# A change to a kernel

A Trainium2 kernel in raw Bass. Each change is traced through the code before it is run; then its result is given, and at the end why.

## The inputs

From the reference program:

~~~python
D_MODEL = 1024
BATCH = 1
SEQ = 1024
DEPTH = 1
D_MIX = D_MODEL
D_POOL = D_MIX // 2
POOL_WINDOWS = (2, 4, 8, 16)
N_POOL_GROUPS = len(POOL_WINDOWS)
POOL_GROUP = D_POOL // N_POOL_GROUPS
HEAD_DIM = 64
D_ATTN = D_MIX - D_POOL
N_HEADS = D_ATTN // HEAD_DIM
N_KV_HEADS = 2
GQA_GROUP = N_HEADS // N_KV_HEADS
D_KV = N_KV_HEADS * HEAD_DIM
WINDOW = 128
BLOCK = 128
IN_WIDTHS = (D_POOL, D_POOL, D_ATTN, D_KV, D_KV, D_ATTN)
D_IN = sum(IN_WIDTHS)
EPS = 1e-6
NEG_INF = -1e30
CHUNK = 64
Q_BLOCK = 128
H_FOX = 8
H_CHK = 8
W_FOX = H_FOX * HEAD_DIM
W_CHK = H_CHK * HEAD_DIM
LEFT_CHUNKS = 8
MAX_REL = 128
N_REL = 2 * MAX_REL + 1
N_BRANCH = 2
D_FF = 4 * D_MODEL
NEG = -1e30
N_IN = 3 * W_FOX + H_FOX + 3 * W_CHK + N_BRANCH * D_MODEL
SPLITS = tuple(np.cumsum([W_FOX, W_FOX, W_FOX, H_FOX, W_CHK, W_CHK, W_CHK]).tolist())
_drawn_inputs = setup_inputs
def setup_inputs(seed=0):
    out = dict(first_inputs(seed))
    for name, value in second_inputs(seed + 1).items():
        if name != "x":
            out[name + "_2"] = value
    return out
def setup_inputs(seed=0):
    import zlib
    import numpy as np
    out = dict(_drawn_inputs(seed))
    spreads = {}
    factors = {'attn_sinks': 5.432,
     'norm1_2': 8.0,
     'rel_bias_2': 3.264,
     'norm2_2': 3.597,
     'final_norm_2': 2.673}
    for name, (base, spread) in spreads.items():
        noise = np.random.default_rng([zlib.crc32(name.encode()), seed]).standard_normal(out[name].shape)
        drawn = base * np.exp(spread * noise) if base else spread * noise
        out[name] = __import__('jax').numpy.asarray(drawn.astype(out[name].dtype))
    for name, factor in factors.items():
        out[name] = (out[name] * factor).astype(out[name].dtype)
    return out
~~~

## The kernel

This version passes the check below. Parts that the changes do not touch are left out, as marked.

~~~python
import concourse.bass as bass
from concourse import mybir
from contextlib import ExitStack
F32 = mybir.dt.float32
F32R = mybir.dt.float32r
ALU = mybir.AluOpType
ACT = mybir.ActivationFunctionType
EPS = 1e-6
NEG = -1e30
BIG = 3.0e38
H = 512
ROUNDS = 6
# ... lines 13 to 17 left out
        self.stream, self.value, self.cost, self.emit, self.after = stream, value, cost, emit, after
        self.begin = self.done = self.behind = None
        self.shared = isinstance(cost, Shared)
        self.urgency = stream.urgency
class Stream:
    def __init__(self, plan, engine, name, urgency, unit=1, slack=0):
        self.engine, self.name, self.urgency, self.unit = engine, name, urgency, unit
        self.slack = slack
        self.steps = []
# ... lines 27 to 39 left out
class Plan:
# ... lines 41 to 43 left out
    def merge(self):
        steps = [s for st in self.streams for s in st.steps]
# ... lines 46 to 56 left out
        users = {}
# ... lines 58 to 70 left out
    def forward(self, ranked):
        queues = {e: [] for e in ("tensor", "vector", "scalar", "gpsimd", "sync")}
        free = dict.fromkeys(queues, 0.0)
        by = {e: [s for s in self.streams if s.engine == e] for e in queues}
        at = {s.name: 0 for s in self.streams}
# ... lines 76 to 131 left out
class Ring:
    def __init__(self, n):
        self.n, self.next, self.users = n, 0, [[] for _ in range(n)]
    def take(self):
        i = self.next % self.n
        self.next += 1
        old, self.users[i] = self.users[i], []
        return i, old
    def free(self, i, *steps):
        self.users[i] = [s for s in steps if s is not None]
# ... lines 142 to 145 left out
def act(n):
    return 95 + 0.83 * n
def dve_shared(n):
    return Shared(75 + 1.04 * n)
# ... lines 150 to 155 left out
def two_block_kernel(nc, xt, w1, wo1, w2, wfa, wba, wbb, wo2, wup, wdn, poolw, vec, alibi, relb,
# ... lines 157 to 159 left out
    oad = nc.dram_tensor("oa_scratch", (4, 128, 1024), F32, kind="Internal").ap()
    obd = nc.dram_tensor("ob_scratch", (4, 128, 1024), F32, kind="Internal").ap()
    gd = nc.dram_tensor("gate_scratch", (16, 128, 1024), F32, kind="Internal").ap()
    cd = nc.dram_tensor("c_scratch", (64, 128), F32, kind="Internal").ap()
    x2d = nc.dram_tensor("x2_scratch", (2, 128, 8, H), F32, kind="Internal").ap()
    fd = nc.dram_tensor("f_scratch", (7, 128, 14, H), F32, kind="Internal").ap()
    fsd = nc.dram_tensor("fs_scratch", (2, 128, 4, H), F32, kind="Internal").ap()
    with ExitStack() as scope:
# ... lines 168 to 185 left out
        cst = sb(scope, "cst", [128, 256])
# ... lines 187 to 190 left out
        Hh, Hl = named["Hh"], named["Hl"]
        Wh = sb(scope, "Wh", [128, 2, 1024], F32R)
        Wl = sb(scope, "Wl", [128, 2, 1024], F32R)
        Wr = sb(scope, "Wr", [128, 3, 1024])
# ... lines 195 to 208 left out
        vt = sb(scope, "vt", [128, H])
# ... lines 210 to 225 left out
        tg = sb(scope, "tg", [128, 2, H])
        T = named
        xa, C, y, xb, xe = T["xa"], T["C"], T["y"], T["xb"], T["xe"]
        acc, hb = T["acc"], T["hb"]
        def ps(name):
            return scope.enter_context(nc.psum_tensor(name, [128, H], F32))
        S = [ps("S%d" % i) for i in range(2)]
        TB = [ps("T%d" % i) for i in range(2)]
        PV = ps("PV")
        DB = [ps("D%d" % i) for i in range(3)] + S
# ... lines 236 to 238 left out
        pe_norm = Stream(P, "tensor", "pe_norm", 0)
# ... lines 240 to 250 left out
        a_ev = Stream(P, "scalar", "act_evac", 3)
        a_w = Stream(P, "scalar", "act_weights", 5)
# ... lines 253 to 261 left out
        v_w = Stream(P, "vector", "dve_weights", 5)
# ... lines 263 to 265 left out
        d_w = [Stream(P, "sync", "dma_w%d" % i, 2, 16) for i in range(3)]
        d_x = [Stream(P, "sync", "dma_x%d" % i, 1, 16) for i in range(8)]
# ... lines 268 to 271 left out
        def dma(stream, dst, src, kb, *after):
            return stream(kb * 1024 / 360.0, lambda e: e.dma_start(dst, src), *after)
        def once(name, dst, src, kb, *after, urgency=1):
            return dma(Stream(P, "sync", name, urgency, 16), dst, src, kb, *after)
        raw_ring, w_ring = Ring(3), Ring(2)
        on_pool = [False]
        def split(src, dst_hi, dst_lo, waits, *loads_after, rows=1):
            r, old = raw_ring.take()
            dst = Wr[:, r, :] if rows == 1 else Wr[:, r, :].rearrange("p (n c) -> p n c", n=rows)
            ld = dma(d_w[r], dst, src, 512, old, *loads_after)
            hi = a_w(act(1024), lambda e: e.copy(dst_hi, Wr[:, r, :]), ld, waits)
            sub = g_w if on_pool[0] else v_w
            lo = sub(pool2(1024) if on_pool[0] else dve_shared(1024), lambda e: e.tensor_tensor(
                dst_lo, Wr[:, r, :], dst_hi.bitcast(F32), ALU.subtract), hi, waits)
            raw_ring.free(r, hi, lo)
            return hi, lo
        def weights(src, rows=1):
# ... lines 289 to 291 left out
        def mm_group(out_ap, terms, waits, cost):
            n = len(terms)
            last = None
            for i in range(0, n, 4):
                part = terms[i:i + 4]
# ... lines 297 to 301 left out
                last = pe(cost * len(part), emit, waits if i == 0 else None, need)
            return last
        def product(wslot, hi, lo, kcount, koff, mh, ml, ready, n=H):
            d, old = d_ring.take()
            wh = lambda k: Wh[:, wslot, (koff + k) * 128:(koff + k + 1) * 128]
            wl = lambda k: Wl[:, wslot, (koff + k) * 128:(koff + k + 1) * 128]
# ... lines 308 to 326 left out
        def run_jobs(order, evac, keep=()):
            for src, key, halves in order:
                job = kept.pop(key) if key in kept else weights(src)
                if key in keep:
                    kept[key] = job
                for half in halves:
                    d, t = proj(job, half)
                    w_ring.free(job[0], t)
                    for x in later:
                        x[0] -= 1
                    while later and later[0][0] <= 0:
                        later.pop(0)[1]()
                    f = evac(key, half, d, t)
                    if f:
                        later.append(list(f))
        def split_to(hi_ap, lo_ap, src, n, waits, after, pool_lo):
            hi = a_norm(act(n), lambda e: e.copy(hi_ap, src), after, waits)
            lo = (g_w if pool_lo else v_nlo)(pool2(n) if pool_lo else dve_shared(n), lambda e: e.tensor_tensor(
                lo_ap, src, hi_ap.bitcast(F32), ALU.subtract), hi, after)
            return hi, lo
        c_ld = once("dma_cst", cst[:, :], consts[:, 0:256], 128, urgency=0)
# ... lines 348 to 354 stand in the diff
        vt_free = [warm]
        s_ring.free(0, warm)
        mhalf = g_n(300, lambda e: e.memset(sm[:, 12:16], -0.5))
# ... lines 358 to 367 left out
        def squares(half, k, src, ready, cs=every, add=None):
            part, x, n = acc[:, half, cs], src[:, half, k, cs], cs.stop - cs.start
            if k == 0:
                s = a_sq(act(n), lambda e: e.activation(part, x, ACT.Square), ready, acc_free[half])
            else:
                i, old = hb_ring.take()
                s = a_sq(act(n), lambda e: e.activation(hb[:, i, cs], x, ACT.Square), ready, old)
                s = (add or v_sq)((pool2 if add else dve_shared)(n), lambda e: e.tensor_tensor(
                    part, part, hb[:, i, cs], ALU.add), s, acc_free[half])
                hb_ring.free(i, s)
            acc_free[half] = [s]
        def rstd(half, cs=every, bank=PV, old=None, extra=None, alone=None):
# ... lines 380 to 405 left out
        def to_h(half, k, src, gcol, rs, waits):
# ... lines 407 to 410 left out
            hi = a_norm(act(H), lambda e: e.copy(Hh[:, half, k, :], hb[:, i, :]), a, waits)
            lo = v_nlo(dve_shared(H), lambda e: e.tensor_tensor(Hl[:, half, k, :], hb[:, i, :],
                                                          Hh[:, half, k, :].bitcast(F32), ALU.subtract), hi, waits)
# ... lines 414 to 417 left out
        xl = [[None] * 4 for _ in range(2)]
        d_x[0].urgency = 0
        for i in range(3):
            d_w[i].urgency = 2 * i + 1
# ... lines 422 to 432 stand in the diff
        v_x = [Stream(P, "vector", "dve_x%d" % i, 4 * i) for i in range(2)]
        hb_ring = Ring(2)
        for half in range(2):
# ... lines 436 to 445 stand in the diff
            rs = rstd(half)
            rsb_ready[half] = a_norm(act(H), lambda e, half=half: e.copy(rsb[:, half, :], PV[:, :]), rs)
            pv_ring.free(0, rsb_ready[half])
        norm1_end = [lo] + rsb_ready
        v_sq.urgency = 0
        hb_ring = Ring(4)
        def scaled(half, d, t):
            return v_ev(dve(H), lambda e: e.tensor_tensor(DB[d][:, :], DB[d][:, :], rsb[:, half, :], ALU.mult), t,
# ... lines 454 to 456 left out
        def q_evac(QQ, half, d, t, waits):
            cs, bank = cols(half), DB[d]
            h0 = a_ev(act(H), lambda e: e.activation(QQ(0)[0:64, cs], bank[0:64, :], ACT.Copy, scale=0.125), t, waits)
# ... lines 460 to 466 left out
        def k_evac(K, kset, half, d, t, waits):
            cs, bank = cols(half), DB[d]
            r = [slice(0, 64), slice(64, 128)]
            for h in range(2):
                hi = a_ev(act(H), lambda e, h=h: e.copy(K[r[h], h, 0, cs], bank[r[h], :]), t, waits)
            ends = [hi]
            for h in range(2):
# ... lines 474 to 476 left out
                ends.append(dma(d_k[kset][half][h], K[r[1 - h], h, :, cs].bitcast(F32), K[r[h], h, :, cs].bitcast(F32),
                                256, lo, waits))
            d_ring.free(d, lo)
            return ends
        def v_copy(d, t, scale=None):
# ... lines 482 to 488 left out
        def v_evac(V, half, ready, waits):
            d, old = d_ring.take()
            def tr(e):
                for b in range(4):
                    m = e.transpose(DB[d][:, b * 128:b * 128 + 128], vt[:, b * 128:b * 128 + 128], ident)
                return m
# ... lines 495 to 498 left out
            hi = a_ev(act(H), lambda e: e.copy(dst[:, :, :, 0:64], src), t, waits)
            lo = v_ev(dve(H), lambda e: e.tensor_tensor(dst[:, :, :, 64:128], src,
                                                        dst[:, :, :, 0:64].bitcast(F32), ALU.subtract), hi, waits)
# ... lines 502 to 549 left out
        def swa_back(row):
# ... lines 551 to 556 left out
            def tr(e):
                for kb in kbs:
                    for hh in range(2):
                        m = e.transpose(TB[ti][:, kb * 256 + hh * 128:kb * 256 + hh * 128 + 128],
                                        SPs[:, pi, hh, kb * 128:kb * 128 + 128], ident)
                return m
# ... lines 563 to 570 left out
            _, pvold = pv_ring.take()
# ... lines 572 to 593 left out
        tg_ring = Ring(2)
# ... lines 595 to 605 left out
        def ev1(key, half, d, t):
# ... lines 607 to 626 left out
            elif kind == "u":
# ... lines 628 to 647 left out
                waits = [last, pb_free[half], attn1_end[-1]]
                if half == 0:
                    m = v_ev(90, lambda e: e.tensor_tensor(pt[:, 0:16], src[:, 16:32], rcp[:, g, :], ALU.mult), waits, rc_ld)
# ... lines 651 to 653 left out
                else:
                    f = v_ev(dve_shared(H), lambda e: e.scalar_tensor_tensor(
                        pt, src[:, 16:528], 1.0 / w, uu[:, 16:528], ALU.mult, ALU.subtract), waits)
# ... lines 657 to 675 left out
        both = [0, 1]
        first = ((12, ("k", 0)), (8, ("q", 0)), (13, ("v", 0)), (9, ("q", 1)))
        places = ((QQs[:, 2, 0, :], QQs[:, 2, 1, :]), (T["W4"][:, 0, :], T["W4"][:, 1, :]),
                  (Wh[:, 0, :], Wl[:, 0, :]), (Wh[:, 1, :], Wl[:, 1, :]))
        def together(half, *jobs):
            banks_ = [d_ring.take() for _ in jobs]
            for ks in ((0,), (1,), (2, 3), (4, 5), (6, 7)):
                for (wh, wl, hi, lo, key), (d, old) in zip(jobs, banks_):
                    for n, (W, X, wr) in enumerate(((wh, Hh, hi), (wh, Hl, hi), (wl, Hh, lo))):
                        def emit(e, ks=ks, n=n, W=W, X=X, d=d):
                            for j in ks:
                                m = e.matmul(DB[d][:, :], W[:, j * 128:j * 128 + 128], X[:, half, j, :],
# ... lines 688 to 690 left out
            h_users[half] = t
            for (wh, wl, hi, lo, key), (d, old) in zip(jobs, banks_):
                f = ev1(key, half, d, t)
# ... lines 694 to 723 stand in the diff
            d_w[i].urgency = 2
        on_pool[0] = True
        d_ring.n = 5
        d_ring.users += [list(s_ring.users[i]) for i in range(2)]
        together(0, resident[0], resident[1])
        together(0, resident[2])
# ... lines 730 to 737 stand in the diff
        for i in range(4):
            spr.users[i] = [st1["freed"]]
        w_ring.free(0, together(1, resident[2]))
        w_ring.free(1, together(1, resident[3]))
# ... lines 742 to 756 left out
        on_pool[0] = False
# ... lines 758 to 764 left out
        for half in range(2):
# ... lines 766 to 769 left out
        for half in range(2):
# ... lines 771 to 798 left out
        for half in range(2):
            on_pool[0] = False
            run_jobs([(wo1[n], n, [half]) for n in range(8)], ev2)
            if half == 0:
                x1_spill0, _, y0_end = residual_and_norm(0)
        x1_spill1, norm2_end, y_end = residual_and_norm(1)
        k_order[:] = range(8)
        x_end = norm2_end + [x1_spill0, x1_spill1]
        nb, osb, fat, SP, PTb = T["nb"], T["os"], T["fat"], T["SP"], T["PTb"]
        fT = tg[0:16, :, :].rearrange("p a b -> p (a b)")
        cq, LL, triu = T["cq"], T["LL"], T["triu"]
        tri_ld = once("dma_triu", triu[:, :], consts[:, 320:448], 64, norm2_end)
        f_parts = {}
        def forget_weights():
            r, rold = raw_ring.take()
            w, wold = w_ring.take()
            ld = dma(d_w[r], Wr[:, r, 0:64], wfa, 32, rold)
            src = Wr[:, r, 0:64].rearrange("p (k c) -> p k c", k=8)
            dst = Wh[:, w, 0:128].rearrange("p (k c) -> p k c", k=8)
            hi = a_w(act(64), lambda e: e.copy(dst[:, :, 0:8], src), ld, wold)
            lo = v_w(dve(64), lambda e: e.tensor_tensor(dst[:, :, 8:16], src, dst[:, :, 0:8].bitcast(F32),
                                                        ALU.subtract), hi)
            raw_ring.free(r, hi, lo)
            return w, dst, lo
        def forget_proj(job, half):
            w, Wf, ready = job
            d, old = d_ring.take()
            terms = [(Wf[:, k, :], Hh[:, half, k, :], h_ready[half][k][0:1] + [ready]) for k in range(8)]
            terms += [(Wf[:, k, :], Hl[:, half, k, :], h_ready[half][k]) for k in range(8)]
            t = mm_group(DB[d][0:16, :], terms, old, 227)
            w_ring.free(w, t)
            h_users[half] = t
            c = a_ev(act(H), lambda e: e.copy(fT[:, half * H:half * H + H], DB[d][0:16, :]), t)
            d_ring.free(d, c)
            f_parts[half] = c
        def forget_cumulate():
            _, old = pv_ring.take()
            def tr(e):
                for b in range(8):
                    m = e.transpose(PV[:, b * 16:b * 16 + 16], fT[:, b * 128:b * 128 + 128], cst[0:16, 0:16])
                return m
            t = pe_norm(8 * 109, tr, f_parts[0], f_parts[1], old)
            tg_ring.free(0, t)
            tg_ring.free(1, t)
            ft = fat[:, :, 0:16]
            z, m_, a_ = fat[:, :, 16:24], fat[:, :, 0:8], fat[:, :, 8:16]
            cp = a_sq(act(128), lambda e: e.copy(ft, PV[:, 0:128].rearrange("p (b c) -> p b c", b=8)), t, norm2_end)
            v = v_res(80, lambda e: e.tensor_tensor(z, fat[:, :, 0:8], fat[:, :, 8:16], ALU.add), cp)
            v = v_res(80, lambda e: e.tensor_tensor(z, z, vc[:, FB:FB + 8].unsqueeze(1).broadcast_to([128, 8, 8]),
                                                   ALU.add), v)
            v = v_res(80, lambda e: e.tensor_scalar(m_, z, 0.0, None, ALU.min), v)
            v = v_res(80, lambda e: e.scalar_tensor_tensor(a_, z, 0.0, m_, ALU.max, ALU.subtract), v)
            a = a_sq(300, lambda e: e.activation(a_, a_, ACT.Exp, scale=-1.0), v)
            v = v_res(80, lambda e: e.tensor_scalar(a_, a_, 1.0, None, ALU.add), a)
            a = a_sq(1600, lambda e: e.activation(a_, a_, ACT.Ln), v)
            v = v_res(80, lambda e: e.tensor_tensor(LL[:, :, :], m_.rearrange("p b h -> p h b"),
                                                   a_.rearrange("p b h -> p h b"), ALU.subtract), a)
            L2 = LL[:, :, :].rearrange("p h b -> p (h b)")
            def cum(e):
                e.matmul(PV[:, 0:64], triu[:, :], L2, start=True, stop=True)
                return e.matmul(PV[:, 64:128], ones, L2, start=True, stop=True)
            t = pe_norm(900, cum, v, cp, tri_ld)
            a = a_sq(act(64), lambda e: e.copy(LL[:, :, :], PV[:, 64:128].rearrange("p (h b) -> p h b", h=8)), t)
            for b in range(1, 7):
                v = v_res(80, lambda e, b=b: e.tensor_tensor(LL[:, :, b], LL[:, :, b - 1], LL[:, :, b], ALU.add), a if b == 1 else v)
            c0 = v_res(100, lambda e: e.tensor_copy(cq[:, :, 0:1], PV[:, 0:64].rearrange("p (h b) -> p h b", h=8)[:, :, 0:1]), v)
            c1 = v_res(100, lambda e: e.tensor_tensor(cq[:, :, 1:8], PV[:, 0:64].rearrange("p (h b) -> p h b", h=8)[:, :, 1:8],
                                                     LL[:, :, 0:7], ALU.add), v)
            t = pe_norm(109, lambda e: e.transpose(PV[0:64, 128:256], cq[:, :, :].rearrange("p h b -> p (h b)"), ident), c1)
            a = a_sq(act(128), lambda e: e.activation(triu[0:64, :], PV[0:64, 128:256], ACT.Copy, scale=-1.0), t)
            pv_ring.free(0, a)
            s = dma(d_s[2], cd, triu[0:64, :], 32, a)
            return c1, s
        slot = []
        for par in range(2):
# ... lines 874 to 877 left out
        cstate = {}
        pair_end = {}
        o_spill = {}
        def head_bias(hd):
            s = hd % 2
            if hd < 8:
                ld = dma(d_nb[s], nb[:, s, :],
                         bass.AP(cd.tensor, hd * 1024, [[0, 128], [1, 1024]]), 512, nb_free[s], cstate["spill"])
                return [ld]
            h = hd - 8
            ld = dma(d_nb[s], nb[:, s, 384:640], relb[h], 128, nb_free[s])
# ... lines 889 to 893 left out
        def row_front(hd, qb, bias):
            par, hh = (hd // 2) % 2, hd % 2
# ... lines 896 to 945 left out
        def pair_back(hd, j, rows):
            par, hh = (hd // 2) % 2, hd % 2
# ... lines 948 to 954 left out
            part = [b for b in blocks if len(b[1]) == 1]
# ... lines 956 to 963 left out
            _, pvold = pv_ring.take()
            n_mm = 2 * len(blocks)
            done = 0
            for gi, grp in enumerate(groups):
# ... lines 968 to 973 left out
                def tr(e, lay=lay, ti=ti):
                    for kb, qs, o in lay:
                        for i, q in enumerate(qs):
                            r = rows[q]
                            c0 = (kb - r["k0"]) * 128
                            m = e.transpose(TB[ti][:, o + i * 128:o + i * 128 + 128],
                                            SP[:, r["pi"], c0:c0 + 128], ident)
                    return m
# ... lines 982 to 1017 left out
        def ev3(key, half, d, t):
# ... lines 1019 to 1031 left out
                c = v_copy(d, t)
                def later():
                    st2["v", pr, half] = v_evac(sl["V"], half, c, old)
                return 1, later
# ... lines 1036 to 1049 stand in the diff
        gbv = lambda n, cs: gb_r[:, n, cs] if n < 1 else gb_x[:, n - 1, cs]
        def gate_place(i):
            return ma if i < 8 else gbv
        def gates(ids, waits=None):
            def ev(i, half, d, t):
                if waits is None:
                    s, old = tg_ring.take()
                    dst = tg[:, s, :]
                else:
                    dst, old = gate_place(i)(i % 8, cols(half)), waits
                a = a_ev(act(H), lambda e: e.activation(dst, DB[d][:, :], ACT.Tanh, scale=0.5), t, old)
                d_ring.free(d, a)
                if waits is None:
                    w = dma(d_g[s], gd[i, :, cols(half)], dst, 256, a)
                    tg_ring.free(s, w)
                    gate_end[i, half] = w
                    gate_spill[s] = w
                else:
                    gate_end[i, half] = a
            run_jobs([(w2[24 + i], i, both) for i in ids], ev)
# ... lines 1070 to 1077 stand in the diff
            n_spilled += windows[pr]
            if pr < 6:
                run_jobs(w2jobs(pr + 2, both), ev3)
# ... lines 1081 to 1083 left out
        def load_o(which, src, waits):
            for i in range(4):
                o_ready[which, i] = split(src[i], oh[:, i, :], ol[:, i, :], waits, list(o_spill[which, i].values()))
# ... lines 1087 to 1098 left out
        def raw_job(src, n):
            r, old = raw4.take()
            return r, dma(d_w4[r], raw_buf(r)[:, 0:n], src, n // 2, old)
        def wslot(buf, i, kn):
            return buf[:, i // 2, (i % 2) * H:(i % 2) * H + kn * 128].rearrange("p (j f) -> p j f", j=kn)
        def operand(src, kn, *ready):
            i, old = wq.take()
            wh, wl = wslot(Wh, i, kn), wslot(Wl, i, kn)
            hi = a_w(act(128 * kn), lambda e: e.copy(wh, src), ready, old)
            lo = v_w(dve_shared(128 * kn), lambda e: e.tensor_tensor(wl, src, wh.bitcast(F32), ALU.subtract), hi, old)
            return i, hi, lo
# ... lines 1110 to 1116 stand in the diff
            (r0, l0), (r1, l1) = jobs
            A11, A12 = cut(r0)
            A21, A22 = cut(r1)
            sx = [x[:, 0:128 * kn].rearrange("p (j f) -> p j f", j=kn) for x in sx_bufs]
            source, used0, used1 = {}, [], []
            cost = pool2(128 * kn)
            if 5 in which:
                s1 = g_s(cost, lambda e: e.tensor_tensor(sx[0], A21, A22, ALU.add), l1, sx_users[0])
                s2 = g_s(cost, lambda e: e.tensor_tensor(sx[1], sx[0], A11, ALU.subtract), s1, l0, sx_users[1])
                source[6], source[5] = (sx[1], s2), (sx[0], s1)
                used1.append(s1)
            if 7 in which:
                s3 = g_s(cost, lambda e: e.tensor_tensor(sx[2], A11, A21, ALU.subtract), l0, l1, sx_users[2])
                source.update({1: (A11, l0), 2: (A12, l0), 4: (A22, l1), 7: (sx[2], s3)})
                used0.append(s3)
                used1.append(s3)
            if 5 in which:
                s4 = g_s(cost, lambda e: e.tensor_tensor(sx[3], A12, sx[1], ALU.subtract), s2, l0, sx_users[3])
                source[3] = (sx[3], s4)
# ... lines 1136 to 1142 stand in the diff
            source, size, mine, raws = {}, {}, {}, []
            for jobs, cut, kn, which, act_slots in classes:
                found, used = weight_sums(jobs, cut, kn, which)
                source.update(found)
                raws += used
# ... lines 1148 to 1154 stand in the diff
                kn, name = size[p], mine[p]
                w, hi, lo = operand(src, kn, ready)
                lows[p] = lo
                sh, sl = slots[name]
                bank = spare if bk == 3 else banks[set_n][bk]
                first = bk not in begun
                begun.add(bk)
                wh, wl = wslot(Wh, w, kn), wslot(Wl, w, kn)
                terms = [(wh[:, k, :], block_of(sh, k), slot_ready[name][k][0:1] + [hi]) for k in range(kn)]
# ... lines 1164 to 1166 left out
                for i in range(0, len(terms), 4):
                    part = terms[i:i + 4]
# ... lines 1169 to 1202 left out
        def load_gate(i, *waits):
            ld = dma(d_gl[i % 4], gate_place(i)(i % 8, slice(0, 1024)), gd[i], 512, gate_end[i, 0], gate_end[i, 1],
                     waits, gate_end.get(i - 4))
# ... lines 1206 to 1212 left out
        place = {"T1": (0, 0), "T3": (1, 0), "T2": (1, 1), "T4": (0, 1)}
# ... lines 1214 to 1216 left out
        for k in range(4):
            ld = dma(d_o4[k], o_raw[:, k, :], oad[k], 512, att_end, list(o_spill[0, k].values()))
# ... lines 1219 to 1224 left out
        for name, (half, j) in place.items():
# ... lines 1226 to 1230 left out
        for k in range(2):
# ... lines 1232 to 1238 left out
            for name in ("T2", "T3", "T1", "T4"):
                src, (sh, sl) = x[place[name]], slots[name]
                hi = a_t(act(H), lambda e, sh=sh, src=src, k=k: e.copy(sh[:, k, :], src), made[name], att_end)
                lo = v_t(dve_shared(H), lambda e, sh=sh, sl=sl, src=src, k=k: e.tensor_tensor(
                    sl[:, k, :], src, sh[:, k, :].bitcast(F32), ALU.subtract), hi, read[name])
                slot_ready[name][k] = [hi, lo]
        wq, raw4, d_w4 = Ring(4), Ring(3), d_w
        to_half_jobs()
        banks = [[DB[0], DB[1], DB[2]], [S[0], S[1], TB[0]]]
        bank_old = [[list(d_ring.users[i]) for i in range(3)],
# ... lines 1249 to 1257 stand in the diff
            def gate_times(half, n, c, done, shared=True):
                dst = ma(n, cols(half))
                f = v_ev((dve_shared if shared else dve)(H), lambda e: e.scalar_tensor_tensor(
# ... lines 1261 to 1263 left out
            def evac(p, bank, t):
# ... lines 1265 to 1276 left out
                if p == 4:
                    c = plus(p1, b, t, s["u2"], s["u3"])
                    part_old[0] = [gate_times(0, n0 + 1, p1, c)]
                    return c
                i, dst, key = (2, u3, "u3") if p == 5 else (1, u2, "u2")
                c = v_ev(dve(H), lambda e: e.tensor_tensor(dst, b, dst, ALU.add), t, s[key])
                part_old[i] = [gate_times(1, n0 + 1 if p == 5 else n0, dst, c)]
                return c
            return evac
# ... lines 1286 to 1298 stand in the diff
            s_ring.users[i] = bank_old[1][i]
        t_ring.users[0] = bank_old[1][2]
        d_ring.next = 0
# ... lines 1302 to 1337 left out
        for half in both:
# ... lines 1339 to 1342 left out
        for half in range(2):
# ... lines 1344 to 1374 left out
        for half in range(2):
# ... lines 1376 to 1394 left out
        run_jobs([(wup[f], f, [0]) for f in range(4)], ev_up, (2, 3))
        for name, half, k0 in (("B11", 0, 0), ("B21", 0, 4), ("B12", 1, 0), ("B22", 1, 4)):
# ... lines 1397 to 1416 left out
        run_jobs([(wup[f], f, [1]) for f in (2, 3, 0, 1)], ev_up)
# ... lines 1418 to 1427 left out
        raw4.users[3] = acc_free[0] + acc_free[1]
# ... lines 1429 to 1432 left out
        group_n[0] = 0
# ... lines 1434 to 1442 left out
        def up_evac(g, separate=False):
            old = stage_old[g % 2]
            one = lambda i: xe[:, g % 2, i, :]
# ... lines 1446 to 1448 left out
            def evac(p, bank, t):
# ... lines 1450 to 1454 left out
                    s["u2"] = v_ev(dve(H), lambda e: e.tensor_tensor(u2b, b, p1b, ALU.add), t, s["p1"], held["u2"])
# ... lines 1456 to 1464 left out
                    s["u3"] = v_ev(dve(H), lambda e: e.tensor_tensor(u3b, b, p1b, ALU.add), t, s["p1"], held["u3"])
                    return s["u3"]
                if p == 5:
                    c = v_ev(dve(H), lambda e: e.tensor_tensor(one(2), b, u3b, ALU.add), t, s["u3"], old)
# ... lines 1469 to 1475 left out
                    c = v_ev(dve(H), lambda e: e.tensor_tensor(one(1), b, p1b, ALU.add), t, s["p1"], old)
# ... lines 1477 to 1482 left out
                c = v_ev(dve(H), lambda e: e.tensor_tensor(one(7), b, u2b, ALU.add), t, s["u2"], old)
# ... lines 1484 to 1525 left out
        for g in range(14):
            evac, finish = up_evac(g, g == 0)
# ... lines 1528 to 1548 left out
        def reload(half, c, after):
            ld = dma(d_x[half * 4 + c], xe[:, half, 2 * c:2 * c + 2, :], x2d[half, :, 2 * c:2 * c + 2, :], 512,
# ... lines 1551 to 1570 left out
        p1_old = [held["p1"], held["u2"]]
        def down_evac(n0, par, have):
            p1t = tg[:, par, :]
            s = {}
            def add(half, n, b, t):
                xk = xe[:, half, n, :]
                x_add[half, n] = v_ev(dve(H), lambda e: e.tensor_tensor(xk, b, xk, ALU.add), t, x_add[half, n])
                return x_add[half, n]
            def add_p1(half, n):
                xk = xe[:, half, n, :]
                x_add[half, n] = g_t(pool2(H), lambda e: e.tensor_tensor(xk, xk, p1t, ALU.add), s["p1"], x_add[half, n])
                return x_add[half, n]
# ... lines 1583 to 1603 stand in the diff
                return add(1, n0, b, t)
            return evac
        def down_cut(kn):
# ... lines 1607 to 1612 left out
        classes = {5: (6, 5, 3), 1: (1, 2, 7, 4)}
# ... lines 1614 to 1623 left out
        for step in range(18):
            at = {}
# ... lines 1626 to 1631 left out
            if 5 not in at and std[1] is None:
                unused += [now[5][p] for p in classes[5]]
                std[1] = fill(fsd[1], 4, [fs_spill[1, f] for f in range(4)])
            j = step % 4
            parts = []
            for n in sorted(set(at.values()), reverse=True):
                c, kn, _ = chunks[n]
                jobs = [raw_job(wdn[c, 2 * j + i, :, 1024 - 256 * kn:1024], 256 * kn) for i in range(2)]
# ... lines 1640 to 1646 stand in the diff
        hb_ring = Ring(4)
        for i in range(4):
            hb_ring.users[i] = [s for u in sx_users for s in u]
# ... lines 1650 to 1652 left out
        d_ring.next = 3 if group_n[0] % 2 == 1 else 0
        for n in range(8):
            squares(0, n, xe, x_add[0, n])
            sums_done[0] = acc_free[0]
        stores = []
        def store(half, k0, k1, cs, *after, by=None):
            if by:
                stores.append(dma(by, out[half, :, k0:k1, cs], xe[:, half, k0:k1, cs], (cs.stop - cs.start) * (k1 - k0) / 2, after))
                return
            s = d_out[len(stores) % len(d_out)]
            stores.append(dma(s, out[half, :, k0:k1, cs], xe[:, half, k0:k1, cs], (cs.stop - cs.start) * (k1 - k0) / 2,
                              after, stores[-len(d_out):][:1] if len(stores) >= len(d_out) else None))
        def last_finals(cuts, one, other):
            def scale(k, cs, bank, *after):
                xk = xe[:, 1, k, cs]
                return v_fin(dve(cs.stop - cs.start), lambda e: e.scalar_tensor_tensor(
# ... lines 1669 to 1679 stand in the diff
            cs = cuts[1]
            n = cs.stop - cs.start
            spread = acc[:, 1, 0:n]
            cp = a_q(act(n), lambda e: e.copy(spread, PV[:, cs]), rs1, sums_done[0], rs0)
            done = [g_q(pool2(n), lambda e, xk=xe[:, 1, k, cs]: e.tensor_tensor(xk, xk, spread, ALU.mult), cp, x_add[1, k])
                    for k in range(2)]
            for k in range(2, 8):
                a = scale(k, cs, other[0], rs1)
# ... lines 1688 to 1705 left out
        v_fin.urgency = 4
        pv_ring.free(0, final(0))
        v_fin.urgency = 1
        quarters = (slice(0, H // 2), slice(H // 2, H))
        spare = unused.pop(0)
        sh, sl = (x.rearrange("p (j k) h -> p j (k h)", j=2) for x in slots[spare])
        places = [(Wh[:, i, :], Wl[:, i, :]) for i in (w_ring.next % 2, 1 - w_ring.next % 2)]
        places += [(sh[:, j, :], sl[:, j, :]) for j in range(2)]
        olds = [w_ring.users[w_ring.next % 2], w_ring.users[1 - w_ring.next % 2], slot_last[spare], slot_last[spare]]
        g_q = Stream(P, "gpsimd", "pool_squares", 1)
# ... lines 1716 to 1719 left out
        for cs in quarters:
            for n in range(8):
                d, old = d_ring.take()
                hi, lo = last_jobs[n // 2]
                wh, wl = (x[:, n % 2 * H:n % 2 * H + H].rearrange("p (k f) -> p k f", k=4) for x in places[n // 2])
                terms = [(wh[:, k, :], fh[:, k, cs], slot_ready[std[1]][k][0:1] + [hi]) for k in range(4)]
                terms += [(wh[:, k, :], fl[:, k, cs], slot_ready[std[1]][k]) for k in range(4)]
                terms += [(wl[:, k, :], fh[:, k, cs], [lo]) for k in range(4)]
                t = mm_group(DB[d][:, 0:H // 2], terms, old, 119)
                xk = xe[:, 1, n, cs]
                f = v_ev(dve(H // 2), lambda e, d=d, xk=xk: e.tensor_tensor(xk, DB[d][:, 0:H // 2], xk, ALU.add),
                         t, x_add[1, n])
                d_ring.free(d, f)
                x_add[1, n] = f
# ... lines 1734 to 1740 stand in the diff
            sums_done[cs.start] = acc_free[1]
        last_finals(quarters, (TB[1], t_ring.users[1]), (TB[0], bank_old[1][2]))
        queues = P.merge()
        written = stores + [x1_spill0, x1_spill1, cstate["spill"]] + [s.steps[-1] for s in d_o + d_g + d_sp]
        with nc.Block() as block:
            @block.tensor
            def _(e):
                P.emit(e, queues["tensor"])
            @block.vector
            def _(e):
                P.emit(e, queues["vector"])
            @block.scalar
            def _(e):
                P.emit(e, queues["scalar"])
            @block.gpsimd
            def _(e):
                P.emit(e, queues["gpsimd"])
            @block.sync
            def _(e):
# ... lines 1760 to 1774 left out
def layouts(i):
    import numpy as np
    def jobs(w, k=8):
# ... lines 1778 to 1796 left out
    a = dict(
        xt=i["x"][0].T.reshape(8, 128, 2, H).transpose(2, 1, 0, 3),
        w1=jobs(i["w_in"][0]),
# ... lines 1800 to 1817 left out
~~~

## The check

Each version is built for the chip and then run in the instruction-level simulator with its race detector on. The run must end, and the outputs must be finite and agree with the reference within bounds. A version can fail by a data race, a semaphore race, a deadlock, NaN or inf, wrong values, a read of memory that it has not written, or a refusal by the build. The simulator fills memory that was never written with NaN and refuses most reads of bytes that still belong to an earlier tile.

## Change 1, to the kernel above

~~~diff
--- before.py
+++ after.py
@@ -348,7 +348,7 @@
         loaded = once("dma_vec", vc[:, :], vec, 34, urgency=-1)
         nsink = v_norm(dve(8), lambda e: e.tensor_scalar(sm[:, 0:8], vc[:, SINK:SINK + 8], -1.0, None, ALU.mult), loaded)
         hsc = v_norm(dve(4), lambda e: e.tensor_scalar(sm[:, 8:12], vc[:, PSC:PSC + 4], 0.5, None, ALU.mult), loaded)
-        n_warm = 12
+        n_warm = 14
         z = g_n(500, lambda e: e.memset(vt[:, :], 0.0))
         for i in range(n_warm):
             warm = pe_warm(430 if i < 12 else 215, lambda e: e.matmul(S[0][:, 0:128], vt[:, 0:128], vt[:, 0:128], start=True, stop=True), z)
@@ -422,11 +422,8 @@
         for half in range(2):
             for c in range(4):
                 d_x[half * 4 + c].urgency = 4 * half + (2 if c else 0)
-                if half + c:
-                    ld = dma(d_x[half * 4 + c], xa[:, half, 2 * c:2 * c + 2, :], xt[half, :, 2 * c:2 * c + 2, :], 512)
-                    xl[half][c] = [ld, ld]
-                else:
-                    xl[0][0] = [once("dma_first%d" % k, xa[:, 0, k, :], xt[0, :, k, :], 256, urgency=k) for k in range(2)]
+                xl[half][c] = dma(d_x[half * 4 + c], xa[:, half, 2 * c:2 * c + 2, :],
+                                  xt[half, :, 2 * c:2 * c + 2, :], 512)
                 d_x[half * 4 + c].urgency = 1
         rsb, rsb_ready = T["rsb"], [None, None]
         a_x = [Stream(P, "scalar", "act_x%d" % i, 4 * i) for i in range(2)]
@@ -436,10 +433,10 @@
             v_sq.urgency = 4 * half
             for c in range(4):
                 for k in (2 * c, 2 * c + 1):
-                    squares(half, k, xa, xl[half][c][k % 2])
+                    squares(half, k, xa, [xl[half][c], loaded])
                     g = vc[:, G_PRE + k:G_PRE + k + 1]
                     hi = a_x[half](act(H) + 130, lambda e, k=k, g=g, half=half: e.activation(
-                        Hh[:, half, k, :], xa[:, half, k, :], ACT.Copy, scale=g), xl[half][c][k % 2], loaded)
+                        Hh[:, half, k, :], xa[:, half, k, :], ACT.Copy, scale=g), xl[half][c], loaded)
                     lo = v_x[half](dve_shared(H), lambda e, k=k, g=g, half=half: e.scalar_tensor_tensor(
                         Hl[:, half, k, :], xa[:, half, k, :], g, Hh[:, half, k, :].bitcast(F32), ALU.mult, ALU.subtract), hi)
                     h_ready[half][k] = [hi, lo]
@@ -694,30 +691,24 @@
                 if f:
                     later.append(list(f))
             return t
-        slices = []
-        def sliced(jobs, parts):
-            took = [raw_ring.take() for _ in jobs]
-            his, los = [[] for _ in jobs], [[] for _ in jobs]
+        def sliced(src, wh, wl, parts):
+            r, old = raw_ring.take()
+            ld = dma(d_w[r], Wr[:, r, :], src, 512, old)
+            his, los = [], []
             for a, b in parts:
-                for i, (src, wh, wl) in enumerate(jobs):
-                    r, old = took[i]
-                    raw = Wr[:, r, a:b]
-                    if a == 0:
-                        ld = once("dma_slice%d" % i, raw, src[:, a:b], (b - a) / 2, old)
-                        slices.append(ld)
-                    else:
-                        ld = dma(d_w[r], raw, src[:, a:b], (b - a) / 2, old)
-                    his[i].append(a_w(act(b - a), lambda e, a=a, b=b, raw=raw, wh=wh: e.copy(wh[:, a:b], raw), ld))
-                    los[i].append(v_w(dve_shared(b - a), lambda e, a=a, b=b, raw=raw, wh=wh, wl=wl: e.tensor_tensor(
-                        wl[:, a:b], raw, wh[:, a:b].bitcast(F32), ALU.subtract), his[i][-1]))
-            for i, (r, old) in enumerate(took):
-                raw_ring.free(r, his[i][-1], los[i][-1])
-            return list(zip(his, los))
+                raw = Wr[:, r, a:b]
+                his.append(a_w(act(b - a), lambda e, a=a, b=b, raw=raw: e.copy(wh[:, a:b], raw), ld))
+                los.append(v_w(dve_shared(b - a), lambda e, a=a, b=b, raw=raw: e.tensor_tensor(
+                    wl[:, a:b], raw, wh[:, a:b].bitcast(F32), ALU.subtract), his[-1]))
+            raw_ring.free(r, his[-1], los[-1])
+            return his, los
         a_w.urgency = v_w.urgency = 1
         resident = []
-        opened = sliced([(w1[n], *place) for (n, key), place in zip(first[:2], places)], ((0, 256), (256, 1024)))
         for (n, key), (wh, wl) in zip(first, places):
-            hi, lo = opened.pop(0) if opened else ([step, step] for step in split(w1[n], wh, wl, None))
+            if len(resident) < 2:
+                hi, lo = sliced(w1[n], wh, wl, ((0, 256), (256, 1024)))
+            else:
+                hi, lo = ([step, step] for step in split(w1[n], wh, wl, None))
             resident.append((wh, wl, hi, lo, key))
         a_w.urgency = v_w.urgency = 5
         for i in range(3):
@@ -730,8 +721,8 @@
         together(0, resident[3])
         flush()
         together(1, resident[0])
-        opening = [xl[0][0][0], loaded, slices[0], xl[0][0][1], slices[1], xl[0][1][0],
-                   d_w[0].steps[0], d_w[1].steps[0], xl[0][2][0], xl[0][3][0], c_ld, d_w[2].steps[0]]
+        opening = [xl[0][0], loaded, d_w[0].steps[0], d_w[1].steps[0], xl[0][1], xl[0][2], xl[0][3],
+                   d_w[2].steps[0], c_ld]
         for first_one, second in zip(opening, opening[1:]):
             second.behind = first_one
         st1["freed"] = together(1, resident[1])
@@ -1036,14 +1027,6 @@
         def w2jobs(pr, halves, kinds="qkv"):
             base = 0 if pr < 4 else 12
             return [(w2[base + {"q": 0, "k": 4, "v": 8}[kd] + pr % 4], (kd, pr), halves) for kd in kinds]
-        run_jobs(w2jobs(0, [0]) + w2jobs(1, [0], "qv"), ev3)
-        forget_proj(forget_weights(), 0)
-        run_jobs(w2jobs(1, [0], "k"), ev3)
-        on_pool[0] = False
-        run_jobs(w2jobs(0, [1]), ev3)
-        forget_proj(forget_weights(), 1)
-        cstate["cq"], cstate["spill"] = forget_cumulate()
-        run_jobs(w2jobs(1, [1]), ev3)
         gate_end = {}
         ma_r, ma_x, gb_r, gb_x = (T[n] for n in ("ma_r", "ma_x", "gb_r", "gb_x"))
         ma = lambda n, cs: ma_x[:, n, cs] if n < 1 else ma_r[:, n - 1, cs]
@@ -1070,8 +1053,17 @@
         d_g = [Stream(P, "sync", "dma_g%d" % i, 0, 16) for i in range(2)]
         d_gl = [Stream(P, "sync", "dma_gl%d" % i, 2, 16) for i in range(4)]
         gate_spill = {}
-        windows = [2, 1, 1, 1, 1, 1, 1, 4]
-        n_spilled = 0
+        run_jobs(w2jobs(0, [0]) + w2jobs(1, [0], "qv"), ev3)
+        forget_proj(forget_weights(), 0)
+        run_jobs(w2jobs(1, [0], "k"), ev3)
+        gates(range(1))
+        on_pool[0] = False
+        run_jobs(w2jobs(0, [1]), ev3)
+        forget_proj(forget_weights(), 1)
+        cstate["cq"], cstate["spill"] = forget_cumulate()
+        run_jobs(w2jobs(1, [1]), ev3)
+        windows = [2, 1, 1, 1, 1, 1, 1, 3]
+        n_spilled = 1
         for pr in range(8):
             attention2(pr)
             gates(range(n_spilled, n_spilled + windows[pr]))
@@ -1110,7 +1102,9 @@
         def block_of(slot, k):
             return slot[k] if isinstance(slot, list) else slot[:, k, :]
         all_order = ((1, 0), (6, 1), (2, 0), (7, 1), (5, 2), (4, 1), (3, 2))
-        one_class_order = ((5, 2), (6, 1), (3, 2), (1, 0), (7, 1), (2, 0), (4, 1))
+        down_order = ((1, 0), (2, 1), (6, 0), (5, 2), (7, 0), (3, 2), (4, 0))
+        down_last_order = ((1, 0), (2, 1), (7, 0), (4, 2))
+        down_first_order = ((5, 2), (6, 0), (3, 2))
         early_order = ((1, 0), (3, 3), (6, 1), (2, 0), (7, 1), (5, 2), (4, 1))
         group_n = [0]
         def weight_sums(jobs, cut, kn, which):
@@ -1136,7 +1130,7 @@
                 used0 += [s2, s4]
                 sx_users[0], sx_users[1] = [s2], [s4]
             return source, ((r0, used0, (1, 2)), (r1, used1, (4,)))
-        def group(classes, evac, spare=None):
+        def group(classes, evac, spare=None, orders=None):
             set_n = group_n[0] % 2
             group_n[0] += 1
             gate = bank_old[set_n]
@@ -1148,7 +1142,7 @@
                 for p in which:
                     size[p], mine[p] = kn, act_slots[p]
             lows, begun = {}, set()
-            for p, bk in early_order if spare else all_order if len(source) == 7 else one_class_order:
+            for p, bk in orders or (early_order if spare else all_order):
                 if p not in source:
                     continue
                 src, ready = source[p]
@@ -1249,9 +1243,9 @@
                     [list(s_ring.users[0]), list(s_ring.users[1]), list(t_ring.users[0])]]
         sx_bufs = [nb[:, 1, 256 * i:256 * i + 256] for i in range(4)]
         sx_users = [list(att_end) for _ in range(4)]
-        part_old = [list(tg_ring.users[0]), list(tg_ring.users[1]), list(vt_free)]
+        part_old = [list(tg_ring.users[0]), list(vt_free), list(tg_ring.users[1])]
         def branch_evac(n0):
-            p1, u2, u3 = tg[:, 0, :], tg[:, 1, :], vt[:, :]
+            p1, u2, u3 = tg[:, 0, :], vt[:, :], tg[:, 1, :]
             s = {}
             def plus(dst, b, *after):
                 return v_ev(dve(H), lambda e: e.tensor_tensor(dst, b, p1, ALU.add), after)
@@ -1286,13 +1280,13 @@
         def half_cut(r):
             halves = raw_buf(r)[:, 0:H].rearrange("p (i j f) -> p i j f", i=2, j=2)
             return halves[:, 0], halves[:, 1]
+        group_n[0] = 1
         for n2 in range(4):
             group([([raw_job(wba[n2][:, i * H:i * H + H], H) for i in range(2)], half_cut, 2, (1, 2, 3, 4, 5, 6, 7), up_slots)],
                   branch_evac(2 * n2))
         t = pe.steps[-1]
-        for i in range(2):
-            tg_ring.users[i] = part_old[i]
-        vt_free[0:] = part_old[2]
+        tg_ring.users[:] = part_old[0], part_old[2]
+        vt_free[0:] = part_old[1]
         for i in range(3):
             d_ring.users[i] = bank_old[0][i]
         for i in range(2):
@@ -1583,21 +1577,25 @@
             def evac(p, bank, t):
                 b = bank[:, :]
                 if p == 1:
-                    s["p1"] = a_ev(act(H), lambda e: e.copy(p1t, b), t, p1_old[par])
-                    p1_old[par] = [add_p1(1, n0 + 1), add_p1(0, n0 + 1)]
+                    f = [add(0, n0, b, t)]
                     if 6 not in have:
-                        p1_old[par].append(add_p1(1, n0))
-                    return s["p1"]
+                        s["p1"] = a_ev(act(H), lambda e: e.copy(p1t, b), t, p1_old[par])
+                        p1_old[par] = [add_p1(1, n0)]
+                        f.append(s["p1"])
+                    return f
+                if p == 2:
+                    return add(0, n0, b, t)
                 if p == 6:
                     f = [add(1, n0, b, t)]
-                    if 1 in have:
-                        p1_old[par].append(add_p1(1, n0))
                     if 7 not in have:
                         f += [add(1, n0 + 1, b, t), add(0, n0 + 1, b, t)]
                     return f
-                if p == 2:
-                    return add(0, n0, b, t)
-                if p in (7, 5):
+                if p == 7:
+                    f = [add(1, n0 + 1, b, t)]
+                    if 6 not in have:
+                        f.append(add(0, n0 + 1, b, t))
+                    return f
+                if p == 5:
                     return add(1, n0 + 1, b, t)
                 if p == 4:
                     return add(0, n0 + 1, b, t)
@@ -1640,7 +1638,8 @@
                 ps = [p for which in at if at[which] == n for p in classes[which]]
                 parts.append((jobs, down_cut(kn), kn, ps, {p: now[which][p] for which in at if at[which] == n
                                                            for p in classes[which]}))
-            group(parts, down_evac(2 * j, step % 2, [p for part in parts for p in part[3]]))
+            group(parts, down_evac(2 * j, step % 2, [p for part in parts for p in part[3]]),
+                  orders=down_order if len(at) == 2 else down_first_order if 5 in at else down_last_order)
         to_whole_jobs()
         for half in range(2):
             acc_free[half] = acc_free[half] + raw4.users[3]
@@ -1669,11 +1668,12 @@
                     xk, xk, vc[:, G_FIN + k:G_FIN + k + 1], bank[:, cs], ALU.mult, ALU.mult), after)
             acc_free[1] = sums_done[cuts[0].start]
             rs0 = rstd(1, cuts[0], *one)
-            first_three = [scale(k, cuts[0], one[0], rs0) for k in range(3)]
-            store(1, 0, 2, cuts[0], first_three[1])
+            early = [scale(k, cuts[0], one[0], rs0) for k in range(8)]
+            for k in range(0, 7, 2):
+                store(1, k, k + 2, cuts[0], early[k + 1])
             acc_free[1] = sums_done[cuts[1].start]
             rs1 = rstd(1, cuts[1], *other, extra=(PV, pv_ring.take()[1]), alone=alone)
-            for k in range(3, 8):
+            for k in range(8, 8):
                 a = scale(k, cuts[0], one[0], v_norm.steps[-1])
                 if k % 2 == 1:
                     store(1, k - 1, k + 1, cuts[0], a)
@@ -1734,7 +1734,7 @@
                 if cs.start and n == 7:
                     alone = square_alone(1, n, xe, f, cs)
                 else:
-                    squares(1, n, xe, f, cs, g_q if cs.start == 0 else None)
+                    squares(1, n, xe, f, cs, g_q if cs.start == 0 or n < 6 else None)
                 if cs.start and n < 2:
                     x_add[1, n] = a_q(act(H // 2) + 60, lambda e, n=n, xk=xk: e.activation(
                         xk, xk, ACT.Copy, scale=vc[:, G_FIN + n:G_FIN + n + 1]), f, a_sq.steps[-1])
~~~

### Trace

1. The hunks in order.
- Warm-up: `n_warm` goes 12 to 14, giving two more matmuls into `S[0]`.
- x loads: `xl[half][c]` becomes one step on `d_x[half * 4 + c]`, the `dma_first` streams go, and `squares` also waits on `loaded`.
- `sliced`: one 512 KB load per job into `Wr[:, r, :]`, then two column parts. The `dma_slice` streams go and `opening` is relisted.
- Block two opening: the projections and `forget_proj` calls move below the gate definitions, and `gates(range(1))` is put between `forget_proj(..., 0)` and `forget_proj(..., 1)`. The gate windows change.
- Order tables: three `down_*` orders, passed to `group` as `orders`.
- `branch_evac`: u2 and u3 swap `vt` and `tg[:, 1, :]`, and `group_n[0] = 1` is set.
- `down_evac`: new accumulation formulas for p 1, 6, 7.
- `last_finals`: all eight scales come early.
- Final squares: more of them go to `g_q`.

2. Warm-up. All 14 use `S[0][:, 0:128]` with `start=True` on one engine after the memset `z`, and `s_ring.free(0, warm)` records the last one. Nothing further is touched.

3. x loads. For half 0, c 0 the slice is `xa[:, 0, 0:2, :]`, covering both k that `dma_first0/1` used to load. For half 1, c 3 it is k 6 and 7. `squares` receives `[xl[half][c], loaded]`, a list where others already pass lists such as `old`. The activation into `Hh` waits on the same load and on `loaded`. Every xa read is covered.

4. `sliced`. Trip one: `r` = 0, a 1024-column load, then parts (0,256) and (256,1024), each read by `a_w` after `ld` and by `v_w` after `his[-1]`. Could the lambdas pick up the wrong `wh`? `wh` and `wl` are parameters, so each call has its own, and a, b, raw are bound as defaults. Job 2 takes r 1, job 3 r 2, job 4 r 0 with the users recorded by `raw_ring.free(r, his[-1], los[-1])`. Both final steps follow earlier parts in their streams, so this closes. In `opening`, none of the linked loads has a compute predecessor in the printed lines, and each appears once, so no cycle is formed.

5. Block two opening: which bytes does `gates(range(1))` write? With `waits` None the evacuation runs `s, old = tg_ring.take()` and `dst = tg[:, s, :]`, a Tanh on `a_ev`, then `w = dma(d_g[s], gd[i, :, cols(half)], dst, 256, a)` and `tg_ring.free(s, w)`. The job list is `(w2[24 + i], i, both)`, so there are two takes from a ring of 2, and both slots are written whatever `next` is.

6. Who else uses `tg` then? `fT = tg[0:16, :, :].rearrange("p a b -> p (a b)")`. `forget_proj(..., 0)` writes `fT[:, 0:512]`, which is `tg[0:16, 0, :]`, and only sets `f_parts[0]`; it does not enter the ring. The old order was forget 0, forget 1, `forget_cumulate` (which does `tg_ring.free(0, t)` and `tg_ring.free(1, t)`), and only then the gates. In the new order a Tanh of the gate lands on `tg[0:16, 0, :]` before the transposes read it. That Tanh is on `a_ev`, after forget half 0 and before forget half 1 in the stream, so the transpose, waiting on `f_parts[1]`, reads gate values for tokens 0 to 511. The forget logits of that half are lost: wrong, finite numbers.

7. Does the loss also lack an order? `forget_proj(..., 1)` emits `c = a_ev(act(H), lambda e: e.copy(fT[:, half * H:half * H + H], DB[d][0:16, :]), t)`. Its only stated wait is `t`, the forget matmul. It writes `tg[0:16, 1, :]`. The gate spill from slot 1 reads `tg[:, 1, :]` by DMA, with completion on `d_g[1]`.
Does anything between wait on that spill? Between them stand `run_jobs(w2jobs(0, [1]), ev3)` and the forget weight load and split; `ev3` is partly left out, but its printed pieces take no `tg` slot, and the matmul's waits are `old` from `d_ring`, `h_ready` and the weight. The bank is freed by `a`, the Tanh, not by `w`. Later DMAs on the sync queue give no completion order: the Trainium skill's DMA page says completion is not FIFO per issuing engine, and only the full semaphore count shows that data has landed. So the ACT write and the DMA read of partitions 0 to 15 of slot 1 are unordered.

8. Could the plan add the edge itself? Steps are given as lambdas and explicit waits, `stream(kb * 1024 / 360.0, lambda e: e.dma_start(dst, src), *after)`, with no operand passed to the plan as data, so printed code offers it no byte ranges. The lines of `merge` are partly left out.

9. The same holds again afterwards. `forget_cumulate` calls `tg_ring.free(0, t)` and `tg_ring.free(1, t)`, which replaces the users `[w]` by `[t]`. The next gate, in window 0, writes `tg[:, s, :]` waiting only on `t`, which follows the forget matmuls and not `w`. A second access to the spilled slot thus loses its order against the first spill, and the next DMA on `d_g[s]` is issued with the first never awaited.

10. Windows: 1 + 2 + 6·1 + 3 = 12, and before 0 + 2 + 6·1 + 4 = 12. The same gates are spilled.

11. `branch_evac`: u2 is `vt` with index 1 and u3 is `tg[:, 1, :]` with index 2. `part_old` starts as tg0, vt, tg1, and the hand-back is `part_old[0], part_old[2]` to the ring and `part_old[1]` to `vt_free`. It agrees. With `group_n[0] = 1` the first group uses set 1, gated by `bank_old[1]`.

12. `down_order`: bank 0 gathers 1, 6, 7, 4; bank 1 holds 2; bank 2 gathers 5, 3. Outputs: (0,n0) = p1 + p2; (1,n0) = (p1+p6) + (p5+p3); (1,n0+1) = (p1+p6+p7) + p5; (0,n0+1) = (p1+p6+p7) + p4. For `down_last_order`, p1 is added to (1,n0) through `p1t`, bank 0 after 7 goes to both n0+1 blocks, and 4 adds in bank 2. `down_first_order` puts p6 into three blocks. The split classes sum to the same four outputs. The bank gating lines are left out.

13. Finals: scales k 0 to 7 run, stores cover pairs 0, 2, 4, 6, and `range(8, 8)` is empty, so each pair of the first quarter is stored once. The added `g_q` work adds `hb` into `acc`, both SBUF, which GpSimd may access.

14. Weighing. The overwritten forget half is certain and would appear as wrong values at comparison. The unordered pair on `tg`, the spill DMA against the next `a_ev` write, is met while the run is going and exists on every schedule, as no wait names `w`. The race detector should report it ahead of the comparison. The forecast is a data race, with wrong values behind it.

Verdict before the run: it fails with a data race (chance of passing: 3 in 100).

### Result

The version failed with a data race.

~~~text
PsumBankConflict: PSUM bank conflict (core 0): Activation READ(S0) and the earlier DVE READ(S0) both use PSUM bank 0, partitions 0-31, and nothing orders them: the earlier instruction is DVE instruction #2424 and engine Activation is only synchronized with DVE instructions through #2418.
Prior Instruction I-16065 : DVE TensorTensor wait:S[pe_dense]>=1758 out=[dt.float32@xe_set:[[8192, 128], [1, 512]]] in=[dt.float32@S0_set:[[512, 128], [1, 512]], dt.float32@xe_set:[[8192, 128], [1, 512]]] op=AluOpType.add  update:S[dve_evac]++1
Current Instruction I-19272 : ACT TensorCopy wait:S[dve_evac]>=410 out=[dt.float32@tg_set:[[1024, 128], [1, 512]]] in=[dt.float32@S0_set:[[512, 128], [1, 512]]]  update:S[act_evac]++1
~~~

## Trying a fix

The message names a DVE read of S0 that adds into `xe`, #2424, waiting for `pe_dense` 1758, and an ACT copy of S0 into `tg`. ACT has synchronized with DVE only through #2418. In `down_evac`, the new p 1 branch issues `add(0, n0, b, t)` and, without p 6, the `p1t` copy of the same bank. Both wait for `t`; `p1_old[par]` cannot name the new add. The old branch had only the copy as bank reader. The copy must wait for `f`, which itself follows `t`; ordering it there leaves the new sums intact. The other printed p branches read the bank on `v_ev` alone. Step 6 of the trace still stands: the early gate overwrites the forget logits in `tg`. It moves behind `forget_cumulate`, so its Tanh waits for the transposes and window 0 waits for its spill.

~~~diff
--- before.py
+++ after.py
@@ -1057,9 +1057,9 @@
         forget_proj(forget_weights(), 0)
         run_jobs(w2jobs(1, [0], "k"), ev3)
-        gates(range(1))
         on_pool[0] = False
         run_jobs(w2jobs(0, [1]), ev3)
         forget_proj(forget_weights(), 1)
         cstate["cq"], cstate["spill"] = forget_cumulate()
+        gates(range(1))
         run_jobs(w2jobs(1, [1]), ev3)
         windows = [2, 1, 1, 1, 1, 1, 1, 3]
@@ -1580,5 +1580,5 @@
                     f = [add(0, n0, b, t)]
                     if 6 not in have:
-                        s["p1"] = a_ev(act(H), lambda e: e.copy(p1t, b), t, p1_old[par])
+                        s["p1"] = a_ev(act(H), lambda e: e.copy(p1t, b), f, p1_old[par])
                         p1_old[par] = [add_p1(1, n0)]
                         f.append(s["p1"])
~~~

The copy follows the add's completion, so the two reads of S0 cannot overlap; the add waits for nothing that needs the copy, so no cycle arises. The early gate takes `tg` slots only after the transposes, and with it the windows still spill 12 gates. What remains is risk from the left-out gating in `group`, which now continues bank 0 behind two engines, and from the last squares and scales, which the stopped run may not have reached. Chance of passing: 77 in 100.

The patched version passed the check.

The run confirms that the patched version meets the check; it was not run on a chip. Waiting for `f` cures the bank conflict and gives up only the overlap of add and copy; letting the add wait for the copy would serve too. The gate's move ends the overwrite of the forget logits, but gives up its place between the two `forget_proj` calls. No run tested either hunk alone, so the move's need is not proven by a run.

## Why change 1 failed

The Trainium skill's PSUM page gives the deciding rule: two engines on one bank and quadrant must be ordered, reads against reads included. It measured ScalarE-read with VectorE-read raising `PSUM_COLLISION` and mostly returning wrong data, so an overlap would harm a chip too. Before the change ScalarE alone read the bank for p 1; `add_p1` on `g_t` read `p1t` from SBUF. `down_last_order` groups, with p 1 and no p 6, lost that protection.

The trace in hindsight. The trace forecast a data race, but for a wrong cause. Step 12 decided the miss: it checked the p 1 sums, but not that `add` and `e.copy(p1t, b)` both read `b`.

Step 14 is false in its forecast: "The race detector should report it ahead of the comparison" named `tg`; the reported race is on `S0`. Steps 7, 9 and 14 infer missing order while parts of `merge` and the emitter are left out. The run speaks against them: ACT had passed the forget copy and the Tanh writes of the gates before it reached the copy of `S0` in `down_evac`, and the race detector had reported nothing on `tg`. So the claims that these accesses are unordered, and that the race exists on every schedule, are false for the schedule that was run. Within one ring a later packet's write does come after an earlier packet's read. The forget weight load, on which the forget matmul and so the copy into `fT` depend, may therefore order the spill's read before that copy. Whether it does rests on the issue order and on how the packets are spread.

Step 6's overwrite of the first forget half follows from printed code, but the failing run stopped at the bank conflict and shows no comparison of values. The patched version has neither that overwrite nor the slot handling doubted in step 9: its early gate takes both `tg` slots after `forget_cumulate` has freed them, and window 0 then finds the spills as their users.

To carry over. When an evacuation of a PSUM bank gains a second reader on another engine, check that the two reads are ordered, directly or through other waits, wherever they touch the same bank and quadrant. A wait of each reader on the matmul alone does not order them, and two reads of a bank collide as well.
